# A change to a kernel

A Trainium2 kernel in raw Bass. Each change is traced through the code before it is run; then its result is given, and at the end why.

## The inputs

From the reference program:

~~~python
D_MODEL = 1024
BATCH = 1
SEQ = 256
DEPTH = 2
CHUNK = 64
Q_BLOCK = 128
HEAD_DIM = 64
N_GROUP_HEADS = 4
N_GROUPS = 4
D_MIX = N_GROUPS * N_GROUP_HEADS * HEAD_DIM
EPS = 1e-6
A_HEADS = N_GROUP_HEADS
A_Q_LORA = 192
A_KV_LORA = 128
A_NOPE = 64
A_ROPE = 32
A_V = HEAD_DIM
ROPE_BASE = 10000.0
B_HEADS = N_GROUP_HEADS
B_HALF = HEAD_DIM // 2
B_V = HEAD_DIM
C_HEADS = N_GROUP_HEADS
C_PREV_CHUNKS = 8
C_REL_CLIP = 128
D_HEADS = N_GROUP_HEADS
D_KV_HEADS = 2
D_WINDOW = 128
D_PREV_CHUNKS = D_WINDOW // CHUNK - 1
T5_BUCKETS = 32
T5_MAX_DIST = 128
T5_HEADS = B_HEADS + D_HEADS
PEER_HEADS = 8
PEER_N_KEYS = 128
PEER_EXPERTS = PEER_N_KEYS * PEER_N_KEYS
PEER_D_KEY = 256
PEER_TOPK = 16
PEER_BLOCK = 128
A_COLS = A_Q_LORA + A_KV_LORA + A_ROPE
B_COLS = 3 * B_HEADS * HEAD_DIM
C_COLS = 3 * C_HEADS * HEAD_DIM
D_COLS = D_HEADS * HEAD_DIM + 2 * D_KV_HEADS * HEAD_DIM
P_IN = A_COLS + B_COLS + C_COLS + D_COLS
kernel_name = "hybrid_parallel_heads_peer_encoder"
def setup_inputs(seed: int = 0) -> dict:
    key = jax.random.key(seed)
    ks = jax.random.split(key, 24)
    def nrm(k, shape, scale):
        return jax.random.normal(k, shape, F32) * scale
    def gain(k, shape):
        return 1.0 + 0.02 * jax.random.normal(k, shape, F32)
    return {
        "x": nrm(ks[0], (BATCH, SEQ, D_MODEL), 1.0),
        "norm_mix": gain(ks[1], (DEPTH, D_MODEL)),
        "w_in": nrm(ks[2], (DEPTH, D_MODEL, P_IN), D_MODEL ** -0.5),
        "mla_q_norm": gain(ks[3], (DEPTH, A_Q_LORA)),
        "mla_kv_norm": gain(ks[4], (DEPTH, A_KV_LORA)),
        "w_uq": nrm(ks[5], (DEPTH, A_Q_LORA, A_HEADS * (A_NOPE + A_ROPE)), A_Q_LORA ** -0.5),
        "w_ukv": nrm(ks[6], (DEPTH, A_KV_LORA, A_HEADS * (A_NOPE + A_V)), A_KV_LORA ** -0.5),
        "qkn_a": gain(ks[7], (DEPTH, 2, A_NOPE + A_ROPE)),
        "qkn_b": gain(ks[8], (DEPTH, 2, B_HALF)),
        "diff_lambda": nrm(ks[9], (DEPTH, 4, B_HALF), 0.1),
        "qkn_c": gain(ks[10], (DEPTH, 2, HEAD_DIM)),
        "relpos_c": nrm(ks[11], (DEPTH, C_HEADS, 2 * C_REL_CLIP + 1), 0.1),
        "qkn_d": gain(ks[12], (DEPTH, 2, HEAD_DIM)),
        "sinks_d": nrm(ks[13], (DEPTH, D_HEADS), 0.5),
        "t5_bias": nrm(ks[14], (T5_BUCKETS, T5_HEADS), 0.1),
        "norm_out": gain(ks[15], (DEPTH, D_MIX)),
        "w_out": nrm(ks[16], (DEPTH, D_MIX, D_MODEL), D_MIX ** -0.5),
        "norm_ffn": gain(ks[17], (DEPTH, D_MODEL)),
        "peer_wq": nrm(ks[18], (DEPTH, D_MODEL, PEER_HEADS * PEER_D_KEY), D_MODEL ** -0.5),
        "peer_keys": nrm(ks[19], (DEPTH, PEER_HEADS, 2, PEER_N_KEYS, PEER_D_KEY // 2), (PEER_D_KEY // 2) ** -0.5),
        "peer_u": nrm(ks[20], (DEPTH, PEER_EXPERTS, D_MODEL), D_MODEL ** -0.5),
        "peer_v": nrm(ks[21], (DEPTH, PEER_EXPERTS, D_MODEL), PEER_HEADS ** -0.5),
    }
def setup_inputs(seed=0):
    import zlib
    import numpy as np
    out = dict(_drawn_inputs(seed))
    spreads = {}
    factors = {'mla_q_norm': 3.414, 'qkn_b': 2.897, 'qkn_d': 3.008, 'sinks_d': 64.0}
    for name, (base, spread) in spreads.items():
        noise = np.random.default_rng([zlib.crc32(name.encode()), seed]).standard_normal(out[name].shape)
        drawn = base * np.exp(spread * noise) if base else spread * noise
        out[name] = __import__('jax').numpy.asarray(drawn.astype(out[name].dtype))
    for name, factor in factors.items():
        out[name] = (out[name] * factor).astype(out[name].dtype)
    return out
~~~

## The kernel

This version passes the check below. Parts that the changes do not touch are left out, as marked.

~~~python
from contextlib import ExitStack
import math
import numpy as np
import concourse.bass as bass
from concourse import mybir
F32 = mybir.dt.float32
F32R = mybir.dt.float32r
U32 = mybir.dt.uint32
F16 = mybir.dt.float16
ALU = mybir.AluOpType
ACT = mybir.ActivationFunctionType
X = mybir.AxisListType.X
P = 128
D = 1024
SEQ = 256
NT = SEQ // P
KD = D // P
# ... lines 18 to 20 left out
HEADS = 16
HD = 64
# ... lines 23 to 29 left out
NSTAT = 32
# ... lines 31 to 47 left out
SPARE_FREE = (4, 4, 8, 8, 8, 8, 8, 16, 16, 16, 16, 16)
USES = NO - QA + 3
FREE_ROWS, LAST_ROW_AT = 12, 122
UBANKS = (1, 3, 4, 5)
YBANKS = (0, 2, 1, 3)
# ... lines 53 to 62 stand in the diff
def t5_bucket(rel):
    nb = 16
    exact = nb // 2
    n = np.abs(rel)
    nf = np.maximum(n, 1).astype(np.float32)
# ... lines 68 to 74 left out
    half = ROPE // 2
# ... lines 76 to 119 left out
    for c, (c0, n, _) in enumerate(CHUNKS):
# ... lines 121 to 132 left out
def over(ap, axis, n):
    a = ap.unsqueeze(axis)
    shape = list(a.shape)
    shape[axis] = n
    return a.broadcast_to(shape)
def build(nc, t, out):
    ctx = ExitStack()
    with ctx:
# ... lines 141 to 161 left out
        gain = small[:, 0:24].rearrange("p (u k) -> p u k", u=3)
        gcol = small[:, 24:33]
        rows_sb = small[:, 33:33 + 2 * AQK + P]
        sink, lam_init = small[:, NSMALL - 6:NSMALL - 2], small[:, NSMALL - 2:]
# ... lines 166 to 172 left out
        ss, ms, rs = sb("ss", [P, NT, NSTAT]), sb("ms", [P, NT, NSTAT]), sb("rs", [P, NT, NSTAT])
# ... lines 174 to 178 left out
        osq_bcd = lists[:, 0:3, :].rearrange("p a n -> p (a n)").rearrange("p (h d) -> p h d", d=HD)
# ... lines 180 to 183 left out
        ps = ctx.enter_context(nc.psum_tensor("ps", [P, 8, 512], F32))
        def part(col, n):
            return grid[:, col:col + n]
        junk = part(2048, 2048).rearrange("p (t d) -> p t d", t=NT)
        oall = part(2048, 2048).rearrange("p (t h d) -> p t h d", t=NT, h=HEADS)
        win = [part(4096 + KD * sum(w for _, w, _ in CHUNKS[:c]), KD * n).rearrange("p (k n) -> p k n", k=KD)
               for c, (_, n, _) in enumerate(CHUNKS)]
        wout = part(15104, KD * D).rearrange("p (k n) -> p k n", k=KD)
# ... lines 192 to 196 left out
        osq = part(4096, 2048).rearrange("p (t h d) -> p t h d", t=NT, h=HEADS)
# ... lines 198 to 252 left out
        def square_x(tt, half):
            c = slice(half * 512, half * 512 + 512)
# ... lines 255 to 266 left out
        (xsq_done, xt_done, w_high, w_rest, w_used, h_ready, hsq_ready, sq_used, gqm_ready, hn_ready, rs_used, kr_ready,
         cqt_done, cqt_ready, up_done, up_copied, qka_ready, tr_done, q_evicted, k_evicted,
         sc_done, negmax_ready, probs_ready, pt_done, pt_ready, pv_done, o_ready, osq_ready, heads_ready,
         ht_done, x_ready, fh_ready, fl_ready, qp_done, qst_ready, ks_done, sraw_ready,
         wq_high, wq_rest, xf_ready, prod_done, act_stored,
         prepped, ones_ready, gelu_used,
         lists_ready, best_shift, wexp_ready, lists_t, listt_ready, hots_ready, dist_ready, hota_act, gate_done, gated,
         y_done, y_chunk, diag_ready, rs_spread, rs_kept, sq_kept, osq_pool, lam_ready, gain_in, picked, gath_used, acts_ready, yt_act, yt_dve, yt_cleared, y_turned, mean_ready, root_ready, rs0_ready, heads0_ready) = (S(n) for n in (
            "xsq_done xt_done w_high w_rest w_used h_ready hsq_ready sq_used gqm_ready hn_ready rs_used kr_ready "
            "cqt_done cqt_ready up_done up_copied qka_ready tr_done q_evicted k_evicted "
            "sc_done negmax_ready probs_ready pt_done pt_ready pv_done o_ready osq_ready heads_ready "
            "ht_done x_ready fh_ready fl_ready qp_done qst_ready ks_done sraw_ready "
            "wq_high wq_rest xf_ready prod_done act_stored "
            "prepped ones_ready gelu_used "
            "lists_ready best_shift wexp_ready lists_t listt_ready hots_ready dist_ready hota_act gate_done gated "
            "y_done y_chunk diag_ready rs_spread rs_kept sq_kept osq_pool lam_ready gain_in picked gath_used acts_ready yt_act yt_dve yt_cleared y_turned mean_ready root_ready rs0_ready heads0_ready").split())
# ... lines 283 to 291 stand in the diff
                (8, "xsq_done xt_done hsq_ready sq_used x_ready xf_ready"),
                (10, "tr_done"),
                (NB // OCT, "ones_ready"),
                (3, "picked"),
# ... lines 296 to 315 left out
        def vcols(kind, n):
            if kind == "A":
                return lambda kb: va[:, kb, n * HD:(n + 1) * HD]
            base = {"B": B0 + 512 + n * HD, "C": C0 + 512 + n * HD, "D": D0 + 384 + (n // 2) * HD}[kind]
            return lambda kb: h[:, kb, base:base + HD]
# ... lines 321 to 335 left out
        NG = len(groups)
        class Chain:
            def __init__(self, eng, s):
                self.eng, self.s, self.n = eng, s, 0
            def step(self, ins):
                ins.then_inc(self.s, 1)
                self.n = self.n + 1
                self.eng.wait_ge(self.s, self.n)
            def did(self, ins):
                ins.then_inc(self.s, 1)
                self.n = self.n + 1
            def before(self):
# ... lines 348 to 351 left out
        def at(v, q, s=None):
            if isinstance(q, int):
                return v[:, q, s, :] if s is not None else v[:, q, :]
            if s is not None:
# ... lines 356 to 367 stand in the diff
        def in_col(c):
            return SEQ if c == NWC - 1 else 0
        def place(b):
            r, u = b % EARLY_RING, b // EARLY_RING
# ... lines 372 to 381 left out
        with nc.Block() as block:
            @block.sync
            def _(sp):
                for l in range(DEPTH):
# ... lines 386 to 422 left out
                    sp.wait_ge(w_used, past[w_used] + NPI)
                    sp.dma_start(wout.rearrange("p k n -> p (k n)"), t["w_out"][l]).then_inc(ld_wout, 16)
                    sp.wait_ge(heads0_ready, past[heads0_ready] + 2)
                    sp.wait_ge(heads_ready, past[heads_ready] + 2)
                    for c in range(4):
                        if c == 3:
                            sp.wait_ge(w_used, past[w_used] + len(pieces))
# ... lines 430 to 437 left out
                    for b in range(NA):
                        slot, landed, use, before = place(b)
                        if before >= 0:
                            sp.wait_ge(prod_done, past[prod_done] + before + 1)
# ... lines 442 to 473 left out
            def _(pool):
                for l in range(DEPTH):
# ... lines 476 to 478 left out
                    for n, (src, w) in enumerate(pieces):
                        if n == NPI + 4:
                            for a, b, need in ((4, 12, NG - 4), (12, 16, NG - 2)):
                                pool.wait_ge(o_ready, past[o_ready] + need)
                                o_ = oall[:, 1, a:b, :]
                                nc.gpsimd.tensor_tensor(osq_bcd[:, a - 4:b - 4, :], o_, o_, ALU.mult).then_inc(osq_pool, 1)
                        pool.wait_ge(w_high, past[w_high] + n + 1)
                        nc.gpsimd.tensor_tensor(wl4[:, n % 4, 0:w], src, wh4[:, n % 4, 0:w].bitcast(F32), ALU.subtract).then_inc(w_rest, 1)
# ... lines 487 to 504 left out
                    for m in range(2 * NR):
# ... lines 506 to 508 left out
                        if m == NR:
                            nc.gpsimd.memset(yt[:, :, own], 0.0).then_inc(yt_cleared, 1)
            @block.tensor
            def _(pe):
                for l in range(DEPTH):
                    past = earlier(l)
                    def tr(dst, src):
                        return nc.tensor.transpose(dst, src, ident[:, :])
                    def mm(dst, a, b, first, last):
                        return nc.tensor.matmul(dst, a, b, start=first, stop=last)
                    if l == 0:
                        pe.wait_ge(s_ident, 16)
                    def turn_input(tt, k, src, done, last=NT - 1):
                        c = k % 2 * SEQ + tt * P
                        ins = tr(ps[:, TBANK[k // 2], c:c + P], src)
                        if tt == last and k % 2:
                            ins.then_inc(done, 1)
                    for half in range(2):
                        for tt in range(NT):
                            if l == 0:
                                pe.wait_ge(s_x[half][tt], 16)
                            elif tt == 0:
                                pe.wait_ge(x_ready, past[x_ready] + (half * NT - NT))
                            for k in range(half * 4, half * 4 + 4):
                                turn_input(tt, k, x[:, tt, k * P:k * P + P], xt_done)
# ... lines 534 to 540 stand in the diff
                        pe.wait_ge(w_high, past[w_high] + n + 1)
                        for i, (a_, w_) in enumerate(((fh, wh4), (fh, wl4), (fl, wh4))):
                            if i == 1:
                                pe.wait_ge(w_rest, past[w_rest] + n + 1)
                            if i == 2 and fresh:
# ... lines 546 to 552 stand in the diff
                            pe.wait_ge(h_ready, past[h_ready] + (2 * c - 2 if c < NWC - 1 else 2 * c))
                        if c == 3:
                            pe.wait_ge(up_copied, past[up_copied] + NT)
                        for n in range(lo, hi):
                            piece(c * KD + n, [in_bank(c, tt) for tt in range(NT)], KORDER[n], in_col(c), n + 1 if c == 0 else 0)
                    def turn_compressed():
                        pe.wait_ge(hn_ready, past[hn_ready] + 1)
                        for tt in range(NT):
                            for u, (c, n) in enumerate(((0, AQK), (AQK, AQK), (Q_LORA, KV_LORA))):
                                ins = tr(ps[0:n, u // 2, (u % 2) * SEQ + tt * P:(u % 2) * SEQ + tt * P + P], h[:, tt, c:c + n])
                        ins.then_inc(cqt_done, 1)
                    def up_project():
                        pe.wait_ge(cqt_ready, past[cqt_ready] + 1)
                        pe.wait_ge(ld_up, past[ld_up] + 32)
                        for tt in range(NT):
                            tk = slice(tt * P, (tt + 1) * P)
                            mm(ps[:, tt, :], cqt[:, 2, tk], wukv, True, True)
                            if tt == 1:
                                pe.wait_ge(h_ready, past[h_ready] + 3)
                            mm(ps[:, 2 + 4 * tt, 0:384], cqt[0:AQK, 0, tk], wuq[:, 0, :], True, False)
                            mm(ps[:, 2 + 4 * tt, 0:384], cqt[0:AQK, 1, tk], wuq[:, 1, :], False, True).then_inc(up_done, 1)
# ... lines 574 to 635 left out
                    def mix(g):
# ... lines 637 to 639 left out
                        if g == NG - 1:
                            keep_busy(6 + g % 2, WARM_MIX, 256)
                        pe.wait_ge(pt_ready, past[pt_ready] + g + 1)
                        for i in range(len(ms_)):
                            v = vcols(kind, ms_[i][3])
                            for kb in range(tt + 1):
                                c = (i * (tt + 1) + kb) * P
                                ins = mm(ps[:, 6 + g % 2, i * HD:(i + 1) * HD], pt[g % 2][:, c:c + P], v(kb), kb == 0, kb == tt)
# ... lines 648 to 651 left out
                    for i in range(2, NG + 3):
                        if 3 <= i < NG:
                            score(i)
                        if i < NG + 2:
                            turn(i - 2)
# ... lines 657 to 679 stand in the diff
                            pe.wait_ge(rs_kept, past[rs_kept] + 1)
                        if s >= 2:
                            pe.wait_ge(sq_kept, past[sq_kept] + s - 1)
                        for tt in range(NT):
                            mm(ps[:, 5 + 2 * (s % 2), tt * P:tt * P + P], qst[:, s % 2, tt * P:tt * P + P], keyt[:, s, :], True, True)
# ... lines 685 to 688 left out
                    def high_seg(s, k, f, last=False):
                        return mm(ps[:, 4 + 2 * (s % 2), 0:SEQ], wh[:, s % 2, k * DK:(k + 1) * DK], f[:, k, :], k == 0 and f is fh, last)
                    def rest_seg(s, ks, last=False):
                        pe.wait_ge(wq_rest, past[wq_rest] + s + 1)
                        for k in ks:
                            ins = mm(ps[:, 4 + 2 * (s % 2), 0:SEQ], wl[:, s % 2, k * DK:(k + 1) * DK], fh[:, k, :], False, last and k == ks[-1])
                        return ins
                    of_half = KORDER[:KD // 2], KORDER[KD // 2:]
                    def first_half(s):
                        pe.wait_ge(wq_high, past[wq_high] + s + 1)
                        for f, done in ((fh, fh_ready), (fl, fl_ready)):
                            for n, k in enumerate(of_half[0]):
                                if s == 0:
                                    pe.wait_ge(done, past[done] + 2 * KD + n + 1)
# ... lines 703 to 707 left out
                    for n, k in enumerate(of_half[1]):
# ... lines 709 to 718 left out
                    rest_seg(1, KORDER, True).then_inc(qp_done, 1)
                    for s in range(2, NSEG):
# ... lines 721 to 724 left out
                        if s == 2:
                            pe.wait_ge(diag_ready, past[diag_ready] + 1)
                            mm(ps[:, 7, SEQ:SEQ + DT], all_ones, diag, True, True).then_inc(rs_spread, 1)
                        for k in KORDER:
                            high_seg(s, k, fl)
                        rest_seg(s, KORDER, True).then_inc(qp_done, 1)
# ... lines 731 to 735 left out
                    def early_product(b):
                        slot, landed, use, before = place(b)
# ... lines 738 to 751 left out
                    def turn_lists():
# ... lines 753 to 757 left out
                        ins.then_inc(lists_t, 1)
# ... lines 759 to 797 left out
                    pe.wait_ge(yt_cleared, past[yt_cleared] + 1)
# ... lines 799 to 807 left out
            def _(act):
                for l in range(DEPTH):
# ... lines 810 to 821 left out
                    def evict(n):
                        c, tt = n // NT, n % NT
                        a, w, nw = CHUNKS[c]
                        src = ps[:, in_bank(c, tt), in_col(c):in_col(c) + w]
                        act.wait_ge(w_used, past[w_used] + (c + 1) * KD)
                        act.wait_ge(rms_ready, past[rms_ready] + 1)
                        if nw:
                            if n >= 2:
                                act.wait_ge(sq_used, past[sq_used] + n - 1)
                            A(hsq[:, n % 2, 0:nw], src[:, 0:nw], ACT.Square, scale=rsx[:, tt, :]).then_inc(hsq_ready, 1)
                        A(h[:, tt, a:a + w], src, ACT.Copy, scale=rsx[:, tt, :]).then_inc(h_ready, 1)
# ... lines 833 to 836 left out
                    def evict_units(g, part_=None):
                        bank = UBANK[g]
                        act.wait_ge(tr_done, past[tr_done] + UORDER.index(g) + 1)
                        if g in outs:
                            for qu, u in outs[g] if part_ is None else outs[g][4 * part_:4 * part_ + 4]:
                                ins = A(qt[:, qu, :], ps[:, bank, u * SEQ:(u + 1) * SEQ], ACT.Copy, scale=gqm[:, qu:qu + 1])
                        else:
                            dst = qt[0:AQK, 16 + 2 * (g - 6):18 + 2 * (g - 6), :] if g < 8 else kt[0:AQK, 5 + 2 * (g - 8):7 + 2 * (g - 8), :]
                            ins = A(dst.rearrange("p u t -> p (u t)"), ps[0:AQK, bank, :], ACT.Copy, scale=SCALE["A"] if g < 8 else 1.0)
                        if part_ != 0:
                            ins.then_inc(q_evicted, 1)
                    def turn_y(chunks):
                        for j in (0, 2):
                            act.wait_ge(y_chunk, chunks + j + 1)
                            A(yt[:, 2 * j:2 * j + 2, NS:], y_pair(j), ACT.Copy).then_inc(yt_act, 1)
                    def high_input(u, lo=0, hi=KD):
# ... lines 853 to 860 stand in the diff
                    def high_pieces(a, b):
                        for n in range(a, b):
                            if n % KD == 0 and n < NPI:
                                act.wait_ge(pre_win[l][n // KD], 16 if l == 0 else 16 * KD)
                            if l == 0 and n == KD // 2:
                                act.wait_ge(s_win, 16)
                            if n == NPI:
                                act.wait_ge(ld_wout, past[ld_wout] + 16)
                            if n >= 4:
                                act.wait_ge(w_used, past[w_used] + n - 3)
                            src, w = pieces[n]
                            A(wh4[:, n % 4, 0:w], src, ACT.Copy).then_inc(w_high, 1)
                    def up_copy(tt):
                        act.wait_ge(up_done, past[up_done] + tt + 1)
                        kv = ps[:, tt, :].rearrange("p (h d) -> p h d", h=4)
                        A(qka[:, tt, 0:4, :], ps[:, 2 + 4 * tt, 0:384].rearrange("p (h d) -> p h d", h=4), ACT.Copy)
                        A(qka[:, tt, 4:8, 0:NOPE], kv[:, :, 0:NOPE], ACT.Copy)
                        A(va[:, tt, :].rearrange("p (h d) -> p h d", h=4), kv[:, :, NOPE:], ACT.Copy).then_inc(up_copied, 1)
                    if l:
                        act.wait_ge(y_done, past[y_done] - 3)
                    if l == 0:
                        high_input(0, 0, KD // 2)
                    high_pieces(0, 2)
                    if l:
                        turn_y(past[y_chunk] - 3)
                    high_pieces(2, 4)
                    high_input(0, KD // 2 if l == 0 else 0)
                    high_pieces(4, KD)
# ... lines 889 to 920 left out
                    def numerators(g):
# ... lines 922 to 930 left out
                        for i in range(len(ms_)):
                            ins = A(probs[:, b, i * n:(i + 1) * n], scores[:, b, i * n:(i + 1) * n], ACT.Exp,
                                    bias=negmax[:, b4, i:i + 1], scale=-1.0, accum_out=rsum[:, b4, i:i + 1])
                        ins.then_inc(probs_ready, 1)
                    def turned(g):
# ... lines 936 to 938 left out
                        A(pt[g % 2], ps[:, 3 + g % 3, :], ACT.Copy).then_inc(pt_ready, 1)
                    def root_of(src, dst, n):
                        act.wait_ge(mean_ready, past[mean_ready] + n)
                        A(dst, src, ACT.Sqrt).then_inc(root_ready, 1)
                    def square_heads(tt, need):
                        act.wait_ge(o_ready, past[o_ready] + need)
                        A(osq[:, tt, :, :].rearrange("p h d -> p (h d)"), oall[:, tt, :, :].rearrange("p h d -> p (h d)"), ACT.Square).then_inc(osq_ready, 1)
                    for i in range(NG + 1):
                        if i < NG:
# ... lines 948 to 950 left out
                            evict(11)
                        if i:
                            turned(i - 1)
                        if NG0 + 1 < i < NG0 + 6:
# ... lines 955 to 971 stand in the diff
                        if s == 0:
                            act.wait_ge(w_used, past[w_used] + len(pieces) - 2)
                        if s == 1:
                            act.wait_ge(w_used, past[w_used] + len(pieces))
                        if s >= 2:
                            act.wait_ge(qp_done, past[qp_done] + s - 1)
                        A(wh[:, s % 2, :].rearrange("p (k c) -> p k c", k=KD), wq_seg(s), ACT.Copy).then_inc(wq_high, 1)
                    squares_of_x(False, (0,))
                    high_input(2, 0, KD // 2)
# ... lines 981 to 983 left out
                    high_input(2, KD // 2)
                    root_of(ms[:, :, 0], root[:, :, 0], 2)
                    def raw_scores(s):
                        act.wait_ge(ks_done, past[ks_done] + s + 1)
                        A(sraw[:, :, s, :], ps[:, 5 + 2 * (s % 2), 0:SEQ].rearrange("p (t k) -> p t k", t=NT), ACT.Copy).then_inc(sraw_ready, 1)
                        for tt in range(NT):
                            ins = A(qsq_out[:, s % 2, tt, :], ps[:, 5 + 2 * (s % 2), SEQ + tt * P:SEQ + tt * P + P], ACT.Square, accum_out=ss[:, tt, s:s + 1])
                        ins.then_inc(sq_kept, 1)
                    for s in range(NSEG):
# ... lines 993 to 995 left out
                        A(qst[:, s % 2, :], ps[:, 4 + 2 * (s % 2), 0:SEQ], ACT.Copy).then_inc(qst_ready, 1)
                        if s + 2 < NSEG:
                            high_q(s + 2)
                        if s == 1:
                            act.wait_ge(rs_spread, past[rs_spread] + 1)
                            A(rs_row, ps[:, 7, SEQ:SEQ + DT], ACT.Copy).then_inc(rs_kept, 1)
# ... lines 1002 to 1012 left out
                    def hot_i(g, s):
                        for k in range(1, GT):
                            A(hota[:, s % 2, k, :], iota[:, :], ACT.Abs, bias=of_token(ikt, g, s, k), scale=-1.0).then_inc(dist_ready, 1)
# ... lines 1016 to 1034 left out
                    A(best[:, :, :], best[:, :, :], ACT.Exp).then_inc(wexp_ready, 1)
                    A(lamt[:, 6:7], ones[:, :], ACT.Gelu_apprx_tanh)
                    for s in range(OCT):
                        gelu(QA - 2, s)
                        if s >= 4:
                            A(late[:, s - 4, :], over(ones[:, 0], 1, OCT * DT), ACT.Copy).then_inc(ones_ready, 1)
                    for s in range(OCT):
                        gelu(QA - 1, s)
                        if s < 6:
                            A(late[:, 4 + s, :], over(ones[:, 0], 1, OCT * DT), ACT.Copy).then_inc(ones_ready, 1)
                        if s == 3:
                            act.wait_ge(lists_t, past[lists_t] + 1)
# ... lines 1047 to 1049 left out
                            A(wkt[:, :], ps[:, 7, 0:SEQ], ACT.Copy).then_inc(listt_ready, 1)
                            act.wait_ge(listt_ready, past[listt_ready] + 1)
# ... lines 1052 to 1056 left out
                    A(acts[:, :], dots[:, :], ACT.Gelu_apprx_tanh).then_inc(acts_ready, 1)
# ... lines 1058 to 1061 left out
            def _(dve):
                ch = Chain(dve, dve_chain)
                for l in range(DEPTH):
# ... lines 1065 to 1068 left out
                    def mean_part(i, o, a, b, scale, to=None):
                        c = (slice(None), slice(o, o + a), b)
                        m, r, y, y2, u = ms[c], rs[c] if to is None else to, root[c], root2[c], magic[c]
                        if i:
                            ch.step(v.tensor_tensor(y2, y, y, ALU.mult))
                            ch.step(v.tensor_tensor(y2, y2, m, ALU.mult))
                            return ch.step(v.scalar_tensor_tensor(out=r if i == 3 else y, in0=y2, scalar=1.5, in1=y, op0=ALU.add, op1=ALU.mult))
                        if scale is None:
                            ch.step(v.tensor_tensor(m, ss[c], over(invn[:, b], 1, a), ALU.mult))
                            ch.step(v.tensor_scalar(m, m, EPS, None, ALU.add))
                        else:
                            ch.step(v.tensor_scalar(m, ss[c], scale, EPS, ALU.mult, ALU.add))
# ... lines 1081 to 1087 stand in the diff
                        ch.did(v.tensor_scalar(mh, m, -0.5, None, ALU.mult))
                        dve.wait_ge(root_ready, past[root_ready] + n)
# ... lines 1090 to 1096 stand in the diff
                        for c, (a, b, scale) in enumerate(scales):
                            ins = v.tensor_scalar(m[:, :, a:b], m[:, :, a:b], scale, EPS, ALU.mult, ALU.add)
                        ch.step(ins)
                        ch.step(v.tensor_scalar(u.bitcast(U32), m.bitcast(U32), 1, None, ALU.logical_shift_right))
                        v.tensor_scalar(mh, m, -0.5, None, ALU.mult)
                        ch.step(v.tensor_scalar(y.bitcast(U32), u.bitcast(U32), -1.0, float(0x5f3759df), ALU.mult, ALU.add))
                        for i in range(3):
                            ch.step(v.tensor_tensor(t_, mh, y, ALU.mult))
                            ch.step(v.tensor_tensor(t_, t_, y, ALU.mult))
                            ch.step(v.scalar_tensor_tensor(out=y, in0=t_, scalar=1.5, in1=y, op0=ALU.add, op1=ALU.mult))
# ... lines 1107 to 1113 stand in the diff
                    def mean_x():
                        dve.wait_ge(xsq_done, past[xsq_done] + 2 * 2 * NT)
                        ch.step(v.tensor_tensor(ss[:, :, 0], sx[:, 0, :], sx[:, 1, :], ALU.add))
                        mean_by_root((slice(None), slice(0, NT), slice(0, 1)), 1.0 / D, 2)
                    dve.wait_ge(pre_small[l], 16)
                    rest_input(0)
                    dve.wait_ge(fl_ready, past[fl_ready] + KD)
                    dve.wait_ge(xsq_done, past[xsq_done] + 2 * NT)
                    ch.step(v.tensor_tensor(stat[0][:, :, 0], sx[:, 0, :], sx[:, 1, :], ALU.add))
                    v.tensor_copy(rsx[:, :, :], mean_ps(1, [(0, 1, 1.0 / D)])).then_inc(rms_ready, 1)
                    if l == 0:
                        dve.wait_ge(s_const, 4 * 16)
# ... lines 1126 to 1131 stand in the diff
                    def square_sums(c):
                        groups_ = STATS[c]
                        if c:
                            dve.wait_ge(rs_used, past[rs_used] + c)
                        else:
                            dve.wait_ge(rms_ready, past[rms_ready] + 1)
                        for tt in range(NT):
# ... lines 1139 to 1141 left out
                            for col, k, w in groups_:
                                ins = v.tensor_reduce(stat[0][:, tt, o:o + k], hsq[:, n % 2, col:col + k * w].rearrange("p (n w) -> p n w", n=k), X, ALU.add)
                                o += k
                            ins.then_inc(sq_used, 1)
                    def norm_chunk(c):
# ... lines 1147 to 1169 left out
                        dve.sem_inc(rs_used, 1)
# ... lines 1171 to 1186 left out
                    for tt in range(NT):
                        v.tensor_copy(qka[:, tt, 4:8, NOPE:], over(h[:, tt, KR0:KR0 + ROPE], 1, 4)).then_inc(kr_ready, 1)
# ... lines 1189 to 1209 left out
                    v.tensor_tensor(x2, r[2], r[3], ALU.add).then_inc(qka_ready, 1)
# ... lines 1211 to 1217 left out
                    def biased(g):
# ... lines 1219 to 1224 left out
                        src = ps[:, b, 0:m * n]
                        dst = scores[:, b, 0:m * n]
                        for i, (_, _, _, j) in enumerate(ms_):
                            row = 12 if kind == "A" else BROW[kind] + j
                            red = v.tensor_tensor_reduce(out=dst[:, i * n:(i + 1) * n], in0=src[:, i * n:(i + 1) * n], in1=bias[:, row, k0:], scale=-1.0,
                                                         scalar=3e38, op0=ALU.add, op1=ALU.min, accum_out=negmax[:, b4, i:i + 1])
                        if kind == "D":
# ... lines 1232 to 1235 left out
                            red = v.tensor_tensor(sinke[:, b4, 0:m], negmax[:, b4, 0:m], sink[:, n0:n0 + m], ALU.add)
                        red.then_inc(negmax_ready, 1)
                    def mixed(g):
# ... lines 1239 to 1241 left out
                        if kind == "D":
                            ch.step(v.tensor_tensor(rsum[:, b, 0:m], rsum[:, b, 0:m], sinke[:, b, 0:m], ALU.add))
                        ch.step(v.reciprocal(rinv[:, b, 0:m], rsum[:, b, 0:m]))
                        src = ps[:, 6 + g % 2, 0:m * HD]
                        if kind == "B":
# ... lines 1247 to 1249 left out
                            s4 = src.rearrange("p (h m d) -> p h m d", m=2, d=HD)
                            both = lists[:, 0, 0:m * HD].rearrange("p (h m d) -> p h m d", m=2, d=HD)
                            ch.step(v.tensor_tensor(both, s4, over(r2, 3, HD), ALU.mult))
                            v.tensor_tensor(oall[:, tt, h0:h0 + w, :], both[:, :, 0, :], both[:, :, 1, :], ALU.add).then_inc(o_ready, 1)
                        else:
# ... lines 1255 to 1287 stand in the diff
                    v.memset(all_ones, 1.0)
                    for half in range(2):
                        dve.wait_ge(w_used, past[w_used] + NPI + KD * (half + 1))
                        for tt in range(NT):
                            add_to_x(tt, half, 4 + tt * 2 + half).then_inc(x_ready, 1)
                        if half == 0:
                            rest_input(2, 0, KD // 2)
                    rest_input(2, KD // 2)
                    mean_x()
                    v.tensor_scalar(diag[:, 0:P - NS], ident[:, NS:], rs[:, 0, 0:1], None, ALU.mult)
                    v.tensor_scalar(diag[:, P - NS:], ident[:, :], rs[:, 1, 0:1], None, ALU.mult).then_inc(diag_ready, 1)
                    ch.step(v.tensor_tensor(rs[:, :, 1], rs[:, :, 0], rs[:, :, 0], ALU.mult))
                    dve.wait_ge(rs_kept, past[rs_kept] + 1)
                    for k in range(KD):
                        src = ps[:, TBANK[k // 2], k % 2 * SEQ:k % 2 * SEQ + SEQ]
                        v.scalar_tensor_tensor(out=xf[:, k, :], in0=src[:, NS:], scalar=gain[:, 2, k:k + 1], in1=rs_row, op0=ALU.mult, op1=ALU.mult).then_inc(xf_ready, 1)
                    def best_keys(s, parts=(0, 1)):
# ... lines 1305 to 1307 left out
                        ch.before()
                        if 0 in parts:
                            for raw, m, xi, tmp in both:
                                ch.did(v.max(m[:, 0:8], raw))
                            ch.before()
                            for raw, m, xi, tmp in both:
                                v.max_index(xi[:, 0:8], m[:, 0:8], raw)
                                ch.did(v.match_replace(tmp, m[:, 0:8], raw, -3e38))
# ... lines 1316 to 1337 left out
                    def scaled_values():
                        ch.did(v.tensor_copy(itf, iti.bitcast(U32)))
                        v.tensor_tensor(vt, vt, over(rsq[:, :, :].rearrange("p t s -> p (t s)"), 2, TOPK), ALU.mult).then_inc(prepped, 1)
# ... lines 1341 to 1385 left out
                    def routing(n):
# ... lines 1387 to 1416 left out
                        if n == 30:
                            ch.before()
                            ch.step(v.tensor_copy(esum[:, :], best[:, :, 0]))
                            v.tensor_tensor(best[:, :, :], best[:, :, :], over(esum[:, :], 2, TOPK), ALU.subtract).then_inc(best_shift, 1)
                        if 31 <= n < 63:
                            decode((n - 31) // 8, (n - 31) % 8)
                        if n == 63:
                            dve.wait_ge(wexp_ready, past[wexp_ready] + 1)
# ... lines 1425 to 1427 left out
                            v.tensor_tensor(best[:, :, :], best[:, :, :], over(esum[:, :], 2, TOPK), ALU.mult).then_inc(lists_ready, 1)
# ... lines 1429 to 1454 left out
                    def dot(n):
# ... lines 1456 to 1459 left out
                        v.tensor_tensor_reduce(out=gath[b], in0=gath[b], in1=xs, scale=1.0, scalar=0.0,
                                               op0=ALU.mult, op1=ALU.add, accum_out=dots[:, n:n + 1]).then_inc(gath_used, 1)
                    def weigh():
# ... lines 1463 to 1466 left out
                        dve.wait_ge(acts_ready, past[acts_ready] + 1)
# ... lines 1468 to 1476 left out
                    def add_row(n):
# ... lines 1478 to 1482 left out
                        else:
                            dve.wait_ge(gath_used, past[gath_used] + m)
                            v.scalar_tensor_tensor(out=acc, in0=gath[b], scalar=amount[:, n:n + 1], in1=acc,
                                                   op0=ALU.mult, op1=ALU.add).then_inc(gath_used, 1)
# ... lines 1487 to 1500 left out
                    dve.sem_inc(gated, 2)
# ... lines 1502 to 1516 left out
                    dve.wait_ge(listt_ready, past[listt_ready] + 1)
# ... lines 1518 to 1539 left out
                    dve.wait_ge(yt_cleared, past[yt_cleared] + 1)
                    for j in (1, 3):
# ... lines 1542 to 1545 left out
                        v.tensor_copy(yt[:, 2 * j:2 * j + 2, NS:], y_pair(j)).then_inc(yt_dve, 1)
# ... lines 1547 to 1566 left out
~~~

## The check

Each version is built for the chip and then run in the instruction-level simulator with its race detector on. The run must end, and the outputs must be finite and agree with the reference within bounds. A version can fail by a data race, a semaphore race, a deadlock, NaN or inf, wrong values, a read of memory that it has not written, or a refusal by the build. The simulator fills memory that was never written with NaN and refuses most reads of bytes that still belong to an earlier tile. The race detector takes semaphore waits and drains, with what follows from them, as order. Queue order serves between TensorE's matmuls and transposes, except in the row-tile case below; on another engine it does not order a compute instruction's write after an earlier compute instruction's read, whatever the distance. It also counts as data races, when nothing orders them, two engines on one PSUM bank and 32-partition quadrant, reads included; two matmuls from different row tiles of one tiling mode into one bank and quadrant; and two Pool instructions in which different Q7 cores both read or both write the same 16 partitions, the cores being counted from each operand's start partition. A wait on an engine's compute instruction covers its earlier compute instructions. Most reads of SBUF or PSUM bytes last written under another tensor's name are refused, padding included.

## Change 1, to the kernel above

~~~diff
--- before.py
+++ after.py
@@ -53,10 +53,12 @@
 PAIRS = [(a, b) for a in range(TOPK) for b in range(TOPK) if (a + 1) * (b + 1) <= TOPK]
 FIRST = [sum(TOPK // (c + 1) for c in range(a)) for a in range(TOPK)]
 NC = len(PAIRS)
-WARM_HEADS, WARM_MIX = 34, 4
+WARM_HEADS, WARM_MIX = 4, 4
 WIN_PARTS = [(c, k, sum(n for _, n, _ in CHUNKS[:c]) * KD + (k + 1) * CHUNKS[c][1]) for c in range(NWC) for k in range(KD)]
 NCOMB = NT * PH
 KORDER = (0, 2, 1, 3, 4, 6, 5, 7)
+HORDER = (2, 4, 3, 5, 6, 0, 7, 1)
+HPAIRS = (1, 2, 3, 0)
 HK = KD // 2 * P
 NSMALL = 24 + 9 + 2 * AQK + P + 4 + 2
 NBIAS = 13
@@ -283,9 +285,9 @@
         PER_LAYER = {}
         for count, which in (
                 (1, "rms_ready gqm_ready cqt_done cqt_ready qka_ready prepped lists_ready best_shift "
-                 "wexp_ready lists_t listt_ready acts_ready rs0_ready yt_cleared diag_ready rs_spread rs_kept"),
+                 "wexp_ready lists_t listt_ready acts_ready yt_cleared diag_ready rs_spread rs_kept"),
                 (2, "osq_ready osq_pool kr_ready up_done up_copied lam_ready y_turned mean_ready root_ready "
-                 "heads_ready heads0_ready yt_act yt_dve"),
+                 "rs0_ready heads_ready heads0_ready yt_act yt_dve"),
                 (3, "k_evicted y_chunk"),
                 (4, "hn_ready rs_used ht_done"),
                 (7, "q_evicted"),
@@ -356,12 +358,12 @@
                 return v[:, bass.ds(q, 1), s, :].rearrange("p a n -> p (a n)")
             return v[:, bass.ds(q, 1), :].rearrange("p a n -> p (a n)")
         pieces = [(win[c][:, k, :], CHUNKS[c][1]) for c in range(NWC) for k in KORDER]
-        pieces += [(wout[:, k, half * 512:half * 512 + 512], 512) for half in range(2) for k in KORDER]
+        pieces += [(wout[:, k, half * 512:half * 512 + 512], 512) for half in range(2) for k in (HORDER, KORDER)[half]]
         NPI = NWC * KD
         wh4, wl4 = (w[:, :, :].rearrange("p a (b n) -> p (a b) n", b=2) for w in (wh, wl))
         TBANK = (0, 2, 1, 3)
-        def of_input(n):
-            k = KORDER[n]
+        def of_input(n, u):
+            k = HORDER[n] if u == 1 else KORDER[n]
             return k, ps[:, TBANK[k // 2], k % 2 * SEQ:k % 2 * SEQ + SEQ]
         def in_bank(c, tt):
             return 6 + tt if c in (1, 3) else 4 + tt
@@ -534,7 +536,7 @@
                     def keep_busy(bank, n, col=0):
                         for _ in range(n):
                             tr(ps[:, bank, col:col + P], ident[:, :])
-                    def piece(n, banks, k, c0=0, fresh=0):
+                    def piece(n, banks, k, c0=0, fresh=0, order=KORDER):
                         w = pieces[n][1]
                         if fresh:
                             pe.wait_ge(fh_ready, past[fh_ready] + fresh)
@@ -546,7 +548,7 @@
                                 pe.wait_ge(fl_ready, past[fl_ready] + fresh)
                             for tt in range(NT):
                                 tk = slice(tt * P, (tt + 1) * P)
-                                ins = mm(ps[:, banks[tt], c0:c0 + w], a_[:, k, tk], w_[:, n % 4, 0:w], k == 0 and i == 0, k == KORDER[-1] and i == 2)
+                                ins = mm(ps[:, banks[tt], c0:c0 + w], a_[:, k, tk], w_[:, n % 4, 0:w], k == order[0] and i == 0, k == order[-1] and i == 2)
                         ins.then_inc(w_used, 1)
                     def project(c, lo=0, hi=KD):
                         if c >= 2 and lo == 0:
@@ -657,23 +659,29 @@
                         if i >= 3:
                             mix(i - 3)
                     keep_busy(4, WARM_HEADS)
-                    for half in range(2):
-                        pe.wait_ge(heads_ready, past[heads_ready] + half + 1)
-                        pe.wait_ge(heads0_ready, past[heads0_ready] + half + 1)
-                        for tt in (1, 0):
-                            for k in range(half * KD // 2, (half + 1) * KD // 2):
-                                turn_input(tt, k, oall[:, tt, 2 * k:2 * k + 2, :].rearrange("p h d -> p (h d)"), ht_done, 0)
+                    def turn_heads(part):
+                        pe.wait_ge(heads_ready, past[heads_ready] + part + 1)
+                        pe.wait_ge(heads0_ready, past[heads0_ready] + part + 1)
+                        for j in HPAIRS[2 * part:2 * part + 2]:
+                            for tt in (1, 0):
+                                for k in (2 * j, 2 * j + 1):
+                                    turn_input(tt, k, oall[:, tt, 2 * k:2 * k + 2, :].rearrange("p h d -> p (h d)"), ht_done, 0)
+                    turn_heads(0)
                     pe.wait_ge(o_ready, past[o_ready] + NG)
+                    keep_busy(4, WARM_HEADS)
                     def turn_x(half):
                         for tt in range(NT):
                             pe.wait_ge(x_ready, past[x_ready] + half * NT + tt + 1)
                             for k in range(half * 4, half * 4 + 4):
                                 turn_input(tt, k, x[:, tt, k * P:k * P + P], xt_done)
                     for half in range(2):
-                        for n, k in enumerate(KORDER):
+                        order = (HORDER, KORDER)[half]
+                        for n, k in enumerate(order):
                             if half and n == KD // 2:
                                 turn_x(0)
-                            piece(NPI + half * KD + n, [4 + tt * 2 + half for tt in range(NT)], k, 0, KD + n + 1 if half == 0 else 0)
+                            if half == 0 and n == KD // 2:
+                                turn_heads(1)
+                            piece(NPI + half * KD + n, [4 + tt * 2 + half for tt in range(NT)], k, 0, KD + n + 1 if half == 0 else 0, order)
                     def key_scores(s):
                         pe.wait_ge(qst_ready, past[qst_ready] + s + 1)
                         if s == 1:
@@ -853,8 +861,8 @@
                         act.wait_ge(pre_small[l], 16)
                         done, before = ((xt_done, 0), (ht_done, 0), (xt_done, 4))[u]
                         for n in range(lo, hi):
-                            k, src = of_input(n)
-                            act.wait_ge(done, past[done] + before + k // 2 + 1)
+                            k, src = of_input(n, u)
+                            act.wait_ge(done, past[done] + before + (HPAIRS.index(k // 2) if u == 1 else k // 2) + 1)
                             if n >= 2:
                                 act.wait_ge(fl_ready, past[fl_ready] + KD * u + n - 1)
                             A(fh[:, k, :], src, ACT.Copy, scale=gain[:, u, k:k + 1]).then_inc(fh_ready, 1)
@@ -955,17 +963,25 @@
                             high_pieces(NPI + i - NG0 - 2, NPI + i - NG0 - 1)
                         if i == NG0 + 4:
                             square_heads(0, NG0)
+                    def first_heads(part):
+                        act.wait_ge(rs0_ready, past[rs0_ready] + part + 1)
+                        for n in range(4 + 8 * part, 8 + 8 * part):
+                            ins = A(oall[:, 0, n, :], oall[:, 0, n, :], ACT.Copy, scale=rs[:, 0, n:n + 1])
+                        ins.then_inc(heads0_ready, 1)
                     A(lamt[:, 7:8], ones[:, :], ACT.Sqrt)
+                    first_heads(0)
+                    high_input(1, 0, 2)
                     act.wait_ge(o_ready, past[o_ready] + NG)
                     A(osq[:, 1, 0:4, :], oall[:, 1, 0:4, :], ACT.Square).then_inc(osq_ready, 1)
+                    high_input(1, 2, 4)
                     root_of(ms[:, :, 0:HEADS], root[:, :, 0:HEADS], 1)
-                    act.wait_ge(rs0_ready, past[rs0_ready] + 1)
-                    for half in range(2):
-                        for n in range(8 * half, 8 * half + 4):
-                            ins = A(oall[:, 0, n, :], oall[:, 0, n, :], ACT.Copy, scale=rs[:, 0, n:n + 1])
-                        ins.then_inc(heads0_ready, 1)
-                    high_input(1)
-                    high_pieces(NPI + 4, len(pieces))
+                    high_pieces(NPI + 4, NPI + 5)
+                    first_heads(1)
+                    high_pieces(NPI + 5, NPI + 6)
+                    high_input(1, 4, 6)
+                    high_pieces(NPI + 6, NPI + 7)
+                    high_input(1, 6)
+                    high_pieces(NPI + 7, len(pieces))
                     def high_q(s):
                         if s % 4 == 0:
                             act.wait_ge(ld_wq[s // 4], past[ld_wq[s // 4]] + 16)
@@ -1081,7 +1097,7 @@
                         ch.step(v.tensor_scalar(u, m.bitcast(U32), 1, None, ALU.logical_shift_right))
                         v.tensor_scalar(m, m, -0.5, None, ALU.mult)
                         ch.step(v.tensor_scalar(y.bitcast(U32), u, -1.0, float(0x5f3759df), ALU.mult, ALU.add))
-                    def mean_by_root(c, scale, n):
+                    def mean_by_root(c, scale, n, parts=None):
                         m, mh, r, y, y2 = ms[c], mhalf[c], rs[c], root[c], root2[c]
                         v.tensor_scalar(m, ss[c], scale, EPS, ALU.mult, ALU.add).then_inc(mean_ready, 1)
                         dve.wait_ge(mean_ready, past[mean_ready] + n)
@@ -1090,7 +1106,9 @@
                         ch.step(v.reciprocal(y, y))
                         ch.step(v.tensor_tensor(y2, y, y, ALU.mult))
                         ch.step(v.tensor_tensor(y2, y2, mh, ALU.mult))
-                        ch.step(v.scalar_tensor_tensor(out=r, in0=y2, scalar=1.5, in1=y, op0=ALU.add, op1=ALU.mult))
+                        for hs in parts or (slice(None),):
+                            ins = v.scalar_tensor_tensor(out=r[:, :, hs], in0=y2[:, :, hs], scalar=1.5, in1=y[:, :, hs], op0=ALU.add, op1=ALU.mult)
+                        ch.step(ins)
                     def mean_ps(w, scales):
                         m, y, u = (a[:, :, 0:w] for a in stat)
                         mh, t_ = ms[:, :, 0:w], root2[:, :, 0:w]
@@ -1107,7 +1125,7 @@
                         return y
                     def rest_input(u, lo=0, hi=KD):
                         for n in range(lo, hi):
-                            k, src = of_input(n)
+                            k, src = of_input(n, u)
                             dve.wait_ge(fh_ready, past[fh_ready] + KD * u + n + 1)
                             v.scalar_tensor_tensor(out=fl[:, k, :], in0=src, scalar=gain[:, u, k:k + 1], in1=fh[:, k, :].bitcast(F32),
                                                    op0=ALU.mult, op1=ALU.subtract).then_inc(fl_ready, 1)
@@ -1126,6 +1144,7 @@
                     for a, b, c, kind in ((0, 4, 5, "C"), (4, 12, 3, "B"), (12, 16, 7, "D")):
                         ins = v.tensor_scalar(gqm[:, a:b], rowmask[:, a:b], gcol[:, c:c + 1], SCALE[kind], ALU.mult, ALU.mult)
                     ins.then_inc(gqm_ready, 1)
+                    ch.did(v.tensor_scalar(gain[:, 1, 2:4], gain[:, 1, 2:4], lam_init[:, 1:2], None, ALU.mult))
                     l2 = lam4[:, :, :].rearrange("p (a b) d -> p a b d", b=2)
                     ch.step(v.tensor_tensor(l2[:, :, 0, :], l2[:, :, 0, :], l2[:, :, 1, :], ALU.mult))
                     v.tensor_reduce(lamt[:, 0:2], l2[:, :, 0, :], X, ALU.add).then_inc(lam_ready, 1)
@@ -1255,33 +1274,43 @@
                             h0 = HROW[kind] + ms_[0][3]
                             v.tensor_tensor(oall[:, tt, h0:h0 + m, :], src.rearrange("p (h d) -> p h d", d=HD),
                                             over(rinv[:, b, 0:m], 2, HD), ALU.mult).then_inc(o_ready, 1)
-                    def sums_by_kind(n):
-                        dve.wait_ge(osq_pool, past[osq_pool] + n + 1)
-                        a, b = ((4, 12), (12, 16))[n]
-                        ch.step(v.tensor_reduce(ss[:, 1, a:b], osq_bcd[:, a - 4:b - 4, :], X, ALU.add))
-                    def sums_of_heads(tt):
-                        dve.wait_ge(osq_ready, past[osq_ready] + 1)
-                        return ch.step(v.tensor_reduce(ss[:, 0, 0:HEADS], osq[:, 0, :, :], X, ALU.add))
+                    def scale_heads(part):
+                        if part == 0:
+                            scaled_ = [(1, slice(4, 12)), (0, slice(8, 12))]
+                        else:
+                            scaled_ = [(1, slice(12, 16)), (1, slice(0, 4)), (0, slice(0, 4))]
+                        for tt, hs in scaled_:
+                            ins = v.tensor_tensor(oall[:, tt, hs, :], oall[:, tt, hs, :], over(rs[:, tt, hs], 2, HD), ALU.mult)
+                        ins.then_inc(heads_ready, 1)
                     for i in range(NG + 3):
                         if i < NG:
                             biased(i)
                         if i == NG:
-                            sums_of_heads(0)
+                            dve.wait_ge(osq_ready, past[osq_ready] + 1)
+                            ch.step(v.tensor_reduce(ss[:, 0, 4:12], osq[:, 0, 4:12, :], X, ALU.add))
                         if i == NG + 1:
-                            sums_by_kind(0)
+                            dve.wait_ge(osq_pool, past[osq_pool] + 1)
+                            ch.step(v.tensor_reduce(ss[:, 1, 4:12], osq_bcd[:, 0:8, :], X, ALU.add))
+                            for r_ in range(4):
+                                mean_part(r_, 0, NT, slice(4, 12), 1.0 / HD)
+                            dve.sem_inc(rs0_ready, 1)
+                            scale_heads(0)
+                        if i == NG + 2:
+                            for a in (0, 12):
+                                ch.step(v.tensor_reduce(ss[:, 0, a:a + 4], osq[:, 0, a:a + 4, :], X, ALU.add))
                         if i >= 3:
                             mixed(i - 3)
-                    sums_by_kind(1)
+                    rest_input(1, 0, 1)
+                    dve.wait_ge(osq_pool, past[osq_pool] + 2)
+                    ch.step(v.tensor_reduce(ss[:, 1, 12:16], osq_bcd[:, 8:12, :], X, ALU.add))
                     dve.wait_ge(osq_ready, past[osq_ready] + 2)
                     ch.step(v.tensor_reduce(ss[:, 1, 0:4], osq[:, 1, 0:4, :], X, ALU.add))
-                    mean_by_root((slice(None), slice(0, NT), slice(0, HEADS)), 1.0 / HD, 1)
-                    ch.step(v.tensor_scalar(rs[:, :, 4:8], rs[:, :, 4:8], lam_init[:, 1:2], None, ALU.mult))
+                    rest_input(1, 1, 2)
+                    mean_by_root((slice(None), slice(0, NT), slice(0, HEADS)), 1.0 / HD, 1, (slice(0, 4), slice(12, 16)))
                     dve.sem_inc(rs0_ready, 1)
-                    for half in range(2):
-                        for tt, hs in ((1, slice(8 * half, 8 * half + 8)), (0, slice(8 * half + 4, 8 * half + 8))):
-                            ins = v.tensor_tensor(oall[:, tt, hs, :], oall[:, tt, hs, :], over(rs[:, tt, hs], 2, HD), ALU.mult)
-                        ins.then_inc(heads_ready, 1)
-                    rest_input(1)
+                    rest_input(1, 2, 3)
+                    scale_heads(1)
+                    rest_input(1, 3)
                     def add_to_x(tt, half, bank):
                         xv = x[:, tt, half * 512:half * 512 + 512]
                         return v.tensor_tensor(xv, xv, ps[:, bank, :], ALU.add)
~~~

### Trace

1. Hunks in order.
- Constants: `WARM_HEADS` goes from 34 to 4; `HORDER` and `HPAIRS` are new.
- Counts: `rs0_ready` goes from 1 to 2 per layer.
- `pieces`: the first half of wout follows `HORDER`. `of_input` takes `u`.
- `piece` takes `order` for its start and stop flags.
- PE: `turn_heads(part)` (banks 2, 1, then 3, 0), a second `keep_busy(4, ...)`, and part 1 placed after four pieces.
- ACT: `high_input` waits through `HPAIRS`; `first_heads(part)` is interleaved with inputs and pieces.
- DVE: `mean_by_root` gets `parts`; `gain[:, 1, 2:4]` is scaled by `lam_init`; sums, means and scaling of heads are split in two parts.

2. Do head sets match the turned columns? Part 0 scales tt 1 heads 4..11 and tt 0 heads 8..11 on DVE, and tt 0 heads 4..7 on ACT (`range(4, 8)`). That is k = 2..5, pairs 1 and 2, which equals `HPAIRS[0:2]`. Part 1 scales tt 1 heads 12..15 and 0..3, tt 0 heads 0..3 on DVE, and 12..15 on ACT. That is k = 6, 7, 0, 1, pairs 3 and 0. Every head is scaled once.

3. Is the lambda factor kept? It was on `rs[:, :, 4:8]`, heads 4..7, hence k = 2, 3. Now `gain[:, 1, 2:4]` carries it, and both `fh` and `fl` use that gain. The write comes after DVE's `pre_small[l]` wait. ACT's first read of it follows `rs0_ready` + 1, raised after chain waits that cover the write. The operand `lam_init[:, 1:2]` is a legal [P, 1] scalar. Values are unchanged.

4. Part 0 statistics on DVE. At i = NG, `osq_ready` + 1 precedes `ss[:, 0, 4:12]`. At i = NG+1, `osq_pool` + 1 precedes `ss[:, 1, 4:12]`; Pool waits for `o_ready` NG-4, and DVE has issued `mixed` up to NG-3, so the count is reachable. `mean_part` runs r_ = 0..3: setup, two iterations to `y`, the third to `rs[:, :, 4:12]`, each ended by `ch.step`. The unsignalled write of `m` times -0.5 is followed by a chained step, which covers it. `dve.sem_inc(rs0_ready, 1)` stands after that wait. The size of `magic` is in a line left out.

5. Does in-place scaling race with squares? Pool's read of oall tt 1 heads 4..11 is over by `osq_pool` + 1. ACT's square of tt 0 is over by `osq_ready` + 1. DVE's own earlier writes of those heads are covered, because Pool and ACT waited for `o_ready` first. For part 1, `osq_pool` + 2 and `osq_ready` + 2 do the same. All are ordered.

6. Could the second mean disturb `rs` while ACT reads it? `mean_by_root` recomputes `ms` and `root` for all 16 columns, but writes `rs` only in 0:4 and 12:16. `first_heads(0)` reads columns 4..7, so nothing overlaps. `first_heads(1)` reads 12..15 after `rs0_ready` + 2; the later `mean_x` writes column 0 only. ACT's Sqrt into `root` follows `mean_ready`, raised by a DVE instruction after the `mean_part` accesses. For `mean_x`, `parts` is None and the single full slice stands.

7. PSUM banks. `HORDER` gives pairs 1, 2, 1, 2, 3, 0, 3, 0, so banks 2, 1, 2, 1, 3, 0, 3, 0. ACT at n waits `fl_ready` KD + n - 1, so DVE can be at n-1 at the same time, never n-2. Neighbours always differ in bank. PE writes bank 1 while ACT may read bank 2, and `turn_heads(1)` writes banks 3 and 0 while entries 2 and 3 read 2 and 1. When ACT reads bank 3 on `ht_done` 3, PE is in bank 0. The two-engine bank rule from the Trainium skill's PSUM page holds throughout.

8. Earlier users of banks 1, 2: `heads_ready` + 1 comes from DVE after every `biased(g)`, so the score reads are done. ACT's `turned` reads of banks 3 to 5 are done before `mix(NG - 1)`, through `pt_ready`. DVE's last two `mixed` calls read banks 7 and 6, while pieces into 4, 6 wait for `o_ready` NG. The second `keep_busy` writes bank 4 behind that same wait, and piece NPI restarts it.

9. Accumulation flags: half 0 starts at `order[0]` = 2, n = 0, and stops at k = 1, n = 7. Half 1 and `project` use `KORDER`, starting at 0 and ending at 7. Weight slot n % 4 comes from `pieces[n]`, built in the same order, so k matches its weight.

10. Deadlock, run by hand with counts relative to the layer. ACT: `first_heads(0)`; entries 0, 1 on `ht_done` 1, 2; square; entry 2 needs fl 9, entry 3 needs fl 10. DVE: entry 0 (fh 9) gives fl 9, then `osq_ready` 2 (ACT is past it), entry 1 gives fl 10, then `mean_ready`. ACT answers with the root. DVE raises `rs0_ready` to 2, entry 2, `scale_heads(1)`, entry 3 (fh 12). ACT's piece NPI+4 needs `w_used` NPI+1: fh 9, fl 9, w_rest NPI+1, all present. Then comes `first_heads(1)`, and NPI+5 needs piece NPI+1, present.

11. Last stretch: ACT entry 4 needs `ht_done` 3. PE reaches `turn_heads(1)` after four pieces, needing fh 12 and fl 12, both given before. `heads_ready` 2 and `heads0_ready` 2 are raised. Entry 5 has `ht_done` 4 and fl 12; NPI+6 needs `w_used` NPI+3; entry 6 needs fl 13 from DVE entry 4; NPI+7 needs `w_used` NPI+4. No cycle forms. Pool only follows `w_high`.

12. Reuse of `fh`: entry 0 overwrites `fh[:, 2]` after `ht_done`, a PE instruction behind all projection reads. For u = 2, `turn_x(0)` still follows half 1's k = 0, 2, 1, 3, and half 0 is complete. Banks 0, 2 are rewritten only after `x_ready`, which DVE raises after `rest_input(1, 3)`. The counts per layer agree: rs0 2, heads 2, heads0 2, ht_done 4, mean and root 2.

13. SP's reload waits stay on `heads_ready` + 2 and `heads0_ready` + 2. All `osq` reads precede the second `heads_ready`, so the overlay of `osq` on the win region stays safe. Destinations of the loads are left out; PE's read of oall was after `heads_ready` before too, and the whole-piece `w_used` wait guards part 3.

14. Weighing: no fault found. The riskiest new access is the early read and write of `rs[:, :, 4:12]` beside the second mean, closed by `(slice(0, 4), slice(12, 16))`. Next is the bank alternation, closed by the `fl_ready` wait and `HORDER`. What remains open is only unseen sizes and load destinations. The forecast is a pass.

Verdict before the run: it passes the check (chance of passing: 85 in 100).

### Result

The version passed the check. It also gave the right result on a Trainium2 chip.

## Why change 1 passed

A near version failed with a data race:

~~~text
RaceCondition: Single-core race (core 0)
WRITE(fhl) without proper synchronization with prior op READ(fhl) which is PE instruction #631, but this WRITE is only synchronized with PE instructions through #620.
Prior Instruction I-3649 :  PE Matmult wait:S[w_rest]>=62 out=[dt.float32@ps_set+2560:[[4096, 128], [1, 512]]] in=[dt.float32r@wl_set+512:[[2048, 128], [1, 512]], dt.float32r@fhl_set:[[4096, 128], [1, 128]]] start_tensor_calc=False stop_tensor_calc=False tile_size=(128, 128) tile_position=(0, 0) 
[cut]
~~~

From that version to this one:

~~~diff
--- before.py
+++ after.py
@@ -359,5 +359,5 @@
             return v[:, bass.ds(q, 1), :].rearrange("p a n -> p (a n)")
         pieces = [(win[c][:, k, :], CHUNKS[c][1]) for c in range(NWC) for k in KORDER]
-        pieces += [(wout[:, k, half * 512:half * 512 + 512], 512) for half in range(2) for k in HORDER]
+        pieces += [(wout[:, k, half * 512:half * 512 + 512], 512) for half in range(2) for k in (HORDER, KORDER)[half]]
         NPI = NWC * KD
         wh4, wl4 = (w[:, :, :].rearrange("p a (b n) -> p (a b) n", b=2) for w in (wh, wl))
@@ -676,10 +676,11 @@
                                 turn_input(tt, k, x[:, tt, k * P:k * P + P], xt_done)
                     for half in range(2):
-                        for n, k in enumerate(HORDER):
+                        order = (HORDER, KORDER)[half]
+                        for n, k in enumerate(order):
                             if half and n == KD // 2:
                                 turn_x(0)
                             if half == 0 and n == KD // 2:
                                 turn_heads(1)
-                            piece(NPI + half * KD + n, [4 + tt * 2 + half for tt in range(NT)], k, 0, KD + n + 1 if half == 0 else 0, HORDER)
+                            piece(NPI + half * KD + n, [4 + tt * 2 + half for tt in range(NT)], k, 0, KD + n + 1 if half == 0 else 0, order)
                     def key_scores(s):
                         pe.wait_ge(qst_ready, past[qst_ready] + s + 1)
~~~

The easiest place to break was the third input's overwrite of `fh`. `high_input(2, 0, KD // 2)` writes k = 0, 2, 1, 3, and its only waits on PE are the `xt_done` counts. Those counts come from `turn_x(0)`, which PE runs in half 1 once `n == KD // 2`. They cover only half 1's first four pieces.

`order = (HORDER, KORDER)[half]` makes those pieces k = 0, 2, 1, 3, exactly the columns about to be rewritten. The matching `pieces` line keeps the weights aligned.

The near version used `HORDER` in both halves, so the first four were 2, 4, 3, 5, and k = 0 and 1 were still to be read at n = 5 and 7. Its message fits n = 5. `ps_set+2560` is bank 5, half 1 with tt 0; `wl_set+512` is slot 1; `fhl_set` at offset 0 is likely `fh[:, 0]`. `w_rest>=62` equals NPI + 8 + 5 + 1 if NPI is 48, a value inferred from the message. The shown part of the message does not name the writing instruction, but the numbers fit ACT's `fh[:, 0]`, which waits for the first `xt_done` of `turn_x(0)`: if that transpose is `#620`, two more transposes, six matmuls of the fifth piece and the third matmul of the sixth end at `#631`.

The rule is the check's and the message's: a write needs synchronization with the prior read, and here it reached only `#620`, not `#631`.

The trace in hindsight. The forecast was right. Step 12 decided it: "`turn_x(0)` still follows half 1's k = 0, 2, 1, 3", though it did not say that the order of half 1 was the critical choice, and step 14 ranked other places as riskiest. Step 7 is false in "writes banks 3 and 0 while entries 2 and 3 read 2 and 1": the fourth piece waits for `fl_ready` KD + 4 = 12, so both entries have ended before `turn_heads(1)`; no fault follows. Step 11 is false in "Pool only follows `w_high`": at `n == NPI + 4` Pool also waits for `o_ready`, as step 4 says; DVE's `mixed` calls meet those waits, so no cycle follows. Steps 4 and 13 left the size of `magic` and the load destinations to left-out lines. The pass settles those doubts for this check, and the chip run gave right values.

To carry over. When the order of matmul pieces changes, list which `fh` columns have been read before each transpose whose semaphore releases their overwrite. Check the half that feeds the next input as well as the half that was meant to change.
